# A change to a kernel

A Trainium2 kernel in Tile. Each change is traced through the code before it is run; then its result is given, and at the end why.

## The inputs

From the reference program:

~~~python
D_MODEL = 1024
BATCH = 1
SEQ = 256
DEPTH = 2
CTX_LEN = 256
GRID_W = 64
MLA_HEADS = 8
MLA_NOPE = 64
MLA_ROPE = 32
MLA_V = 64
MLA_QK = MLA_NOPE + MLA_ROPE
Q_LORA = 768
KV_LORA = 256
NA_HEADS = 8
NA_DIM = 64
NA_KH = 8
NA_KW = 16
D_FF = 4 * D_MODEL
N_BRANCH = 2
ROPE_BASE = 10000.0
ROPE_PAIRS = MLA_ROPE // 4
EPS = 1e-6
Q_BLOCK = 128
OFF_CQ = N_BRANCH * D_MODEL
OFF_CKV = OFF_CQ + Q_LORA
OFF_KR = OFF_CKV + KV_LORA
OFF_NA = OFF_KR + MLA_ROPE
IN_COLS = OFF_NA + 3 * NA_HEADS * NA_DIM
kernel_name = "hybrid_mla_natten_dit_trunk"
_drawn_inputs = setup_inputs
def setup_inputs(seed: int = 0) -> dict:
    key = jax.random.key(seed)
    ks = jax.random.split(key, 24)
    L = DEPTH
    gain = lambda k, n: 1.0 + _normal(k, (L, n), 0.1)
    return {
        "x": _normal(ks[0], (BATCH, SEQ, D_MODEL), 1.0),
        "c": _normal(ks[1], (BATCH, D_MODEL), 1.0),
        "ctx": _normal(ks[2], (BATCH, CTX_LEN, D_MODEL), 1.0),
        "c_ctx": _normal(ks[3], (D_MODEL,), 1.0),
        "w_ada": _normal(ks[4], (L, D_MODEL, 6 * D_MODEL), D_MODEL ** -0.5),
        "b_ada": _normal(ks[5], (L, 6 * D_MODEL), 0.02),
        "g_attn": gain(ks[6], D_MODEL),
        "w_in": _normal(ks[7], (L, D_MODEL, IN_COLS), D_MODEL ** -0.5),
        "g_qa": gain(ks[8], Q_LORA),
        "w_uq": _normal(ks[9], (L, Q_LORA, MLA_HEADS * MLA_QK), Q_LORA ** -0.5),
        "g_kva": gain(ks[10], KV_LORA),
        "w_ukv": _normal(ks[11], (L, KV_LORA, MLA_HEADS * (MLA_NOPE + MLA_V)), KV_LORA ** -0.5),
        "g_mla_q": gain(ks[12], MLA_QK),
        "g_mla_k": gain(ks[13], MLA_QK),
        "g_na_q": gain(ks[14], NA_DIM),
        "g_na_k": gain(ks[15], NA_DIM),
        "rpb": _normal(ks[16], (L, NA_HEADS, 2 * NA_KH - 1, 2 * NA_KW - 1), 0.1),
        "w_mla_o": _normal(ks[17], (L, MLA_HEADS * MLA_V, D_MODEL), (MLA_HEADS * MLA_V) ** -0.5),
        "w_na_o": _normal(ks[18], (L, NA_HEADS * NA_DIM, D_MODEL), (NA_HEADS * NA_DIM) ** -0.5),
        "w_out": _normal(ks[19], (L, D_MODEL, D_MODEL), D_MODEL ** -0.5),
        "g_mlp": gain(ks[20], D_MODEL),
        "w_ff1": _normal(ks[21], (L, D_MODEL, D_FF), D_MODEL ** -0.5),
        "w_ff2": _normal(ks[22], (L, D_FF, D_MODEL), D_FF ** -0.5),
    }
def setup_inputs(seed=0):
    import zlib
    import numpy as np
    out = dict(_drawn_inputs(seed))
    spreads = {}
    factors = {'g_attn': 3.37,
     'g_qa': 8.0,
     'g_kva': 3.461,
     'g_mla_q': 8.0,
     'g_mla_k': 8.0,
     'g_na_q': 8.0,
     'g_na_k': 8.0,
     'rpb': 8.0}
    for name, (base, spread) in spreads.items():
        noise = np.random.default_rng([zlib.crc32(name.encode()), seed]).standard_normal(out[name].shape)
        drawn = base * np.exp(spread * noise) if base else spread * noise
        out[name] = __import__('jax').numpy.asarray(drawn.astype(out[name].dtype))
    for name, factor in factors.items():
        out[name] = (out[name] * factor).astype(out[name].dtype)
    return out
~~~

## The kernel

This version passes the check below. Parts that the changes do not touch are left out, as marked.

~~~python
from contextlib import ExitStack
import concourse.bass as bass
import concourse.tile as tile
from concourse import mybir
from concourse._compat import with_exitstack
F32 = mybir.dt.float32
F32R = mybir.dt.float32r
AF = mybir.ActivationFunctionType
ALU = mybir.AluOpType
AX = mybir.AxisListType.X
D = 1024
KD = 8
DEPTH = 2
LC = 256
LX = 256
TT = LC + LX
GW = 64
ROWS = LX // GW
NH = 8
NOPE = 64
RD = 32
HD = 64
QK = NOPE + RD
QL = 768
KVL = 256
DFF = 4096
OFF_CQ = 2 * D
OFF_CKV = OFF_CQ + QL
OFF_KR = OFF_CKV + KVL
OFF_NA = OFF_KR + RD
RW = 31
RPB = 15 * RW
EPS = 1e-6
NRAW, NHL, NTMP = 5, 3, 5
NG0 = 6
CQ = ((0,1,2),(3,4,5),())
NSP = (4, 4, 4)
QSC = float(QK) ** -0.5
NSC = float(HD) ** -0.5
@with_exitstack
def trunk(ctx: ExitStack, tc, t):
    nc = tc.nc
    PSUM = bass.MemoryType.PSUM
    const = ctx.enter_context(tc.tile_pool(name="const", bufs=1))
    wp = ctx.enter_context(tc.tile_pool(name="w", bufs=1))
    act = ctx.enter_context(tc.tile_pool(name="act", bufs=1))
    sp = ctx.enter_context(tc.tile_pool(name="sp", bufs=1))
    pp = ctx.enter_context(tc.tile_pool(name="pp", bufs=1, space=PSUM))
    BANKS = {"A": 2, "B": 3, "C": 2, "D": 1}
    def ps(tag):
        return pp.tile([128, 512], F32, tag="ps" + tag, name="ps" + tag, bufs=BANKS[tag])
    cyc = [0]
    def psx():
        cyc[0] += 1
        return ps("ABCBABC"[cyc[0] % 7])
    ident = const.tile([128, 128], F32, name="ident")
    nc.sync.dma_start(out=ident, in_=t["ident"])
    rev = const.tile([128, 128], F32, name="rev")
    wmask = const.tile([128, GW], F32, name="wmask")
    ropec = const.tile([128, 2, 2, RD], F32, name="ropec")
    ropeq = const.tile([128, DEPTH, 2, 2, RD], F32, name="ropeq")
    gqr = const.tile([128, DEPTH, RD], F32, name="gqr")
    gkr = const.tile([128, DEPTH, RD], F32, name="gkr")
    gcm = const.tile([QK, DEPTH], F32, name="gcm")
    gcn = const.tile([128, DEPTH], F32, name="gcn")
    def bc(ap2d):
        return bass.AP(tensor=ap2d.tensor, offset=ap2d.offset, ap=[[0, 128]] + list(ap2d.ap))
    ones = const.tile([128, 4], F32, name="ones")
    nc.vector.memset(ones[:, 0:1], 1.0 / D)
    nc.vector.memset(ones[:, 1:2], 1.0 / QL)
    nc.vector.memset(ones[:, 2:3], 1.0 / KVL)
    nc.vector.memset(ones[:, 3:4], 1.0)
    mhalf = const.tile([128, 1], F32, name="mhalf")
    nc.vector.memset(mhalf, -0.5)
    NPR = 48 + 8 + 8 + 6 + 2
    prow = [const.tile([NPR, 128], F32, name=f"prow{l}") for l in range(DEPTH)]
    crow = const.tile([16, 128], F32, name="crow")
    pT = const.tile([128, DEPTH, NPR], F32, name="pT")
    cT = const.tile([128, 16], F32, name="cT")
    xT_d = tc.dram_tile([128, KD, TT], F32, name="xT_d")
    g_d = tc.dram_tile([128, 16, TT], F32, name="g_d")
    def mm3(out, sh, sl, mh, ml, first, last):
        nc.tensor.matmul(out, sh, mh, start=first, stop=False)
        nc.tensor.matmul(out, sh, ml, start=False, stop=False)
        nc.tensor.matmul(out, sl, mh, start=False, stop=last)
    def raw_tile():
        return wp.tile([128, 1024], F32, tag="raw", name="raw", bufs=NRAW)
    def hl_tile():
        hi = wp.tile([128, 1024], F32R, tag="whi", name="whi", bufs=NHL)
        lo = wp.tile([128, 1024], F32R, tag="wlo", name="wlo", bufs=NHL)
        return hi, lo
    def v3(tl, k, n):
        return tl[:, : k * n].rearrange("p (k n) -> p k n", k=k)
    def wraw(w, k0, kc, c0, cols, alt=None):
        raw = v3(alt() if alt else raw_tile(), kc, cols)
        nc.sync.dma_start(
            out=raw,
            in_=w[k0 * 128:(k0 + kc) * 128, c0:c0 + cols].rearrange("(k p) f -> p k f", p=128),
        )
        return raw
    def wsplit(src, k, n):
        hi, lo = hl_tile()
        hi, lo = v3(hi, k, n), v3(lo, k, n)
        nc.scalar.activation(out=hi, in_=src, func=AF.Copy)
        nc.vector.tensor_tensor(out=lo, in0=src, in1=hi.bitcast(F32), op=ALU.subtract)
        return hi, lo
    def proj_a(w, k0, kc, f0, nf, moves, cols, evac, bank=None):
        mh, ml = moves
        N = cols.stop - cols.start
        per = 8 // kc
        for f in range(0, nf, per):
            raw = wraw(w, k0, kc, (f0 + f) * 128, per * 128)
            h, lo = wsplit(raw, kc, per * 128)
            for j in range(per):
                fs = slice(j * 128, (j + 1) * 128)
                o = (ps(bank[(f + j) % len(bank)]) if bank else psx())[:, :N]
                for k in range(kc):
                    mm3(o, h[:, k, fs], lo[:, k, fs], mh(k)[:, cols], ml(k)[:, cols], k == 0, k == kc - 1)
# ... lines 119 to 122 left out
    def step(n=1):
        while n and side:
            if next(side[0], side) is side:
                side.pop(0)
            else:
                n -= 1
    def rsqrt(dst, src):
        n = 1
        for d in src.shape[1:]:
            n *= d
        e = mhalf[:, 0:1].to_broadcast([128, n])
        return nc.gpsimd.tensor_tensor(out=dst, in0=src, in1=e, op=ALU.pow)
    silu = const.tile([128, KD, 32], F32, name="silu")
    modT = [const.tile([128, 48, 2], F32, name=f"modT{l}") for l in range(DEPTH)]
    A1 = [const.tile([128, KD, 2], F32, name=f"A1_{l}") for l in range(DEPTH)]
    A2 = [const.tile([128, KD, 2], F32, name=f"A2_{l}") for l in range(DEPTH)]
    G1 = [const.tile([128, KD, 2], F32, name=f"G1_{l}") for l in range(DEPTH)]
    def mod_use(l, j, f, n, m):
        if j in (1, 4):
            go = 48 if j == 1 else 56
            A = (A1 if j == 1 else A2)[l]
            nc.vector.scalar_tensor_tensor(
                out=A[:, f:f + n, :], in0=m, scalar=1.0,
                in1=pT[:, l, go + f:go + f + n].unsqueeze(2).to_broadcast([128, n, 2]),
                op0=ALU.add, op1=ALU.mult)
        if j == 2:
            nc.vector.tensor_scalar(out=G1[l][:, f:f + n, :], in0=m, scalar1=0.5, scalar2=None, op0=ALU.mult)
    def ada_unit(l, j, f, bank="C", alt=None, defer=False, n=2):
        c0 = j * 8 + f
        o = ps(bank)
        for r in range(2):
            raw = wraw(t["w_ada"][l], r * 4, 4, c0 * 128, n * 128, alt)
            for g in range(4):
                k = r * 4 + g
                nc.tensor.matmul(
                    o[32 * g:32 * g + 32, :n * 128], silu[:, k], raw[:, g],
                    start=(r == 0), stop=(r == 1),
                    tile_position=(0, 32 * g),
                )
        s = sp.tile([128, 256], F32, tag="ada", name="ada", bufs=2)
        nc.scalar.activation(out=s[:, :n * 128], in_=o[:, :n * 128], func=AF.Copy)
        def second():
            o2 = ps(bank)
            for b in range(n):
                nc.tensor.transpose(o2[:, b * 128:(b + 1) * 128], s[:, b * 128:(b + 1) * 128], ident)
            m = modT[l][:, c0:c0 + n, :]
            nc.vector.tensor_reduce(
                out=m, in_=o2[:, :n * 128].rearrange("p (b g z) -> p b z g", b=n, g=4)[:, :, 0:2, :],
                op=ALU.add, axis=AX,
            )
            nc.vector.tensor_tensor(
                out=m, in0=m, in1=pT[:, l, c0:c0 + n].unsqueeze(2).to_broadcast([128, n, 2]), op=ALU.add)
            mod_use(l, j, f, n, m)
        if not defer:
            return second()
        ada_late.append(second)
    ada_late = []
    def ada_side(parts, acc):
        for l, j in parts:
            a = acc()
            for k in range(KD):
                raw = wraw(t["w_ada"][l], k, 1, j * D, D)[:, 0]
                for z in range(2):
                    sc = silu[:, k, z:z + 1]
                    if k == 0:
                        nc.vector.tensor_scalar(out=a[:, z], in0=raw, scalar1=sc, scalar2=None, op0=ALU.mult)
                    else:
                        nc.vector.scalar_tensor_tensor(out=a[:, z], in0=raw, scalar=sc, in1=a[:, z],
                                                       op0=ALU.mult, op1=ALU.add)
                yield
            o = ps("C")
            for g in range(4):
                nc.tensor.matmul(o[32 * g:32 * g + 32, :], ones[:, 3:4].to_broadcast([128, 32]),
                                 a[:, g // 2, g % 2 * 512:g % 2 * 512 + 512], start=True, stop=True,
                                 tile_position=(0, 32 * g))
            s = sp.tile([128, TT], F32, tag="tmp", name="ada", bufs=NTMP)
            nc.scalar.activation(out=s, in_=o, func=AF.Copy)
            yield
            o = ps("C")
            for b in range(4):
                nc.tensor.transpose(o[:, b * 128:(b + 1) * 128], s[:, b * 128:(b + 1) * 128], ident)
            m = modT[l][:, j * 8:j * 8 + 8, :]
            o = o.rearrange("p (b z h i) -> p z h b i", b=4, z=2, h=2)[:, :, :, :, 0]
# ... lines 206 to 210 left out
    def r_tok(acc, T, col):
        nt = T // 128
        o = ps("D")
        for i in range(nt):
            nc.tensor.matmul(o[:, i:i + 1], acc[:, i * 128:(i + 1) * 128], ones[:, col:col + 1],
                             start=True, stop=True)
        ms = sp.tile([128, 4], F32, tag="ms", name="ms", bufs=2)
        nc.vector.tensor_scalar(out=ms[:, :nt], in0=o[:, :nt], scalar1=EPS, scalar2=None, op0=ALU.add)
        r = sp.tile([128, 4], F32, tag="rt", name="rt", bufs=4)
        rsqrt(r[:, :nt], ms[:, :nt])
        return r
    def r_bcast(r, T, bank="D"):
        o = ps(bank)
        for i in range(T // 128):
            nc.tensor.matmul(o[:, i * 128:(i + 1) * 128], r[:, i:i + 1].to_broadcast([128, 128]), ident,
                             start=True, stop=True)
        return o
    def sumsq(xT, T):
        acc = sp.tile([128, TT], F32, tag="acc", name="acc", bufs=2)
        for k in range(KD):
            sq = sp.tile([128, TT], F32, tag="tmp", name="sq", bufs=NTMP)
            if k == 0:
                nc.scalar.activation(out=acc[:, :T], in_=xT[:, k, :], func=AF.Square)
            else:
                nc.scalar.activation(out=sq[:, :T], in_=xT[:, k, :], func=AF.Square)
                nc.vector.tensor_tensor(out=acc[:, :T], in0=acc[:, :T], in1=sq[:, :T], op=ALU.add)
        return acc
    def norm_apply(k, xT, R, A, SH, hh, hl, streams):
        T = streams[-1][1].stop
        u = sp.tile([128, TT], F32, tag="tmp", name="u", bufs=NTMP)
        for s, c in streams:
            nc.vector.scalar_tensor_tensor(out=u[:, c], in0=xT[:, k, c], scalar=A[:, k, s:s + 1],
                                           in1=R[:, c], op0=ALU.mult, op1=ALU.mult)
        for s, c in streams:
            nc.scalar.activation(out=hh[:, k, c], in_=u[:, c], func=AF.Identity, bias=SH[:, k, s:s + 1])
        for s, c in streams:
            nc.vector.scalar_tensor_tensor(out=hl[:, k, c], in0=u[:, c], scalar=SH[:, k, s:s + 1],
                                           in1=hh[:, k, c].bitcast(F32), op0=ALU.add, op1=ALU.subtract)
    def atile(tag, T=TT, dt=F32R, n=8):
        a = act.tile([128, 4096], dt, tag=tag, name=tag, bufs=2 if tag in "hG" else 1)
        return a[:, :n * T].rearrange("p (k n) -> p k n", k=n)
    def load_rows(l, eng):
        o = 0
        for src, n in ((t["b_ada"][l], 48), (t["g_attn"][l], 8), (t["g_mlp"][l], 8), (t["g_qa"][l], 6),
                       (t["g_kva"][l], 2)):
            eng.dma_start(out=prow[l][o:o + n, :], in_=src.rearrange("(r q) -> r q", q=128))
            o += n
    def rows_t(l):
        o = ps("D")
        nc.tensor.transpose(o[:, :NPR], prow[l], ident[:NPR, :NPR])
        nc.vector.tensor_copy(pT[:, l, :], o[:, :NPR])
    warm = const.tile([128, 1], F32, name="warm")
# ... lines 263 to 266 left out
    xpool = pre_ctx.enter_context(tc.tile_pool(name="pre", bufs=1))
    xT = xpool.tile([128, KD, TT], F32, name="xT")
    gcm2 = xpool.tile([NOPE, DEPTH], F32, name="gcm2")
    gcn2 = xpool.tile([128, DEPTH], F32, name="gcn2")
    xrow = act.tile([128, 4096], F32, tag="G", name="xrow", bufs=2).rearrange("p (i d) -> p i d", i=4)
    for i in range(4):
        src = t["ctx"] if i < 2 else t["x"]
        nc.sync.dma_start(out=xrow[:, i], in_=src[0, (i % 2) * 128:(i % 2 + 1) * 128, :])
    load_rows(0, nc.scalar)
    o = ps("D")
    nc.tensor.transpose(o[:, :16], crow, ident[:16, :16])
    nc.vector.tensor_copy(cT, o[:, :16])
    nc.vector.memset(silu, 0.0)
    e = const.tile([128, 16], F32, name="e")
    nc.scalar.activation(out=e, in_=cT, func=AF.Exp, scale=-1.0)
    nc.vector.tensor_scalar(out=e, in0=e, scalar1=1.0, scalar2=None, op0=ALU.add)
    nc.vector.reciprocal(out=e, in_=e)
    for z in range(2):
        cs = slice(8 - 8 * z, 16 - 8 * z)
        nc.vector.tensor_tensor(out=silu[:, :, z], in0=cT[:, cs], in1=e[:, cs], op=ALU.mult)
    rows_t(0)
    def late_consts():
        dma = nc.gpsimd.dma_start
        dma(out=gqr, in_=bc(t["g_mla_q"][:, NOPE:QK]))
        dma(out=gkr, in_=bc(t["g_mla_k"][:, NOPE:QK]))
        dma(out=ropec, in_=t["rope"])
        dma(out=gcm[0:NOPE, :], in_=t["g_mla_q"][:, 0:NOPE].rearrange("l d -> d l"))
        dma(out=gcm2, in_=t["g_mla_k"][:, 0:NOPE].rearrange("l d -> d l"))
        for z in (0, HD):
            dma(out=gcn[z:z + HD, :], in_=t["g_na_q"].rearrange("l d -> d l"))
            dma(out=gcn2[z:z + HD, :], in_=t["g_na_k"].rearrange("l d -> d l"))
        dma(out=rev, in_=t["rev"])
        dma(out=wmask, in_=t["wmask"])
        load_rows(1, nc.gpsimd)
        keep, v = tc.keep_in_program_order, nc.vector
        keep(v.memset(gcm[NOPE:QK, :], 1.0))
        keep(v.tensor_scalar(out=gqr, in0=gqr, scalar1=QSC, scalar2=None, op0=ALU.mult))
        keep(v.scalar_tensor_tensor(out=gcm[0:NOPE], in0=gcm[0:NOPE], scalar=QSC, in1=gcm2, op0=ALU.mult, op1=ALU.mult))
        keep(v.scalar_tensor_tensor(out=gcn, in0=gcn, scalar=NSC, in1=gcn2, op0=ALU.mult, op1=ALU.mult))
        for l in range(DEPTH):
            keep(v.tensor_tensor(out=ropeq[:, l].rearrange("p a b d -> p (a b) d"),
                                 in0=ropec.rearrange("p a b d -> p (a b) d"),
                                 in1=gqr[:, l, :].unsqueeze(1).to_broadcast([128, 4, RD]), op=ALU.mult))
    def load_xT(k):
        o = ps("ABBABBAB"[k])
        for i in range(4):
            nc.tensor.transpose(o[:, i * 128:(i + 1) * 128], xrow[:, i, k * 128:(k + 1) * 128], ident)
        if k % 2:
            nc.vector.tensor_copy(xT[:, k, :], o)
        else:
            nc.scalar.activation(out=xT[:, k, :], in_=o, func=AF.Copy)
    for k in range(KD):
        load_xT(k)
    ss0 = const.tile([128, 4], F32, name="ss0")
    for i in range(4):
        junk = xpool.tile([128, D], F32, tag="junk", name="junk", bufs=1)
        nc.scalar.activation(out=junk, in_=xrow[:, i], func=AF.Square, accum_out=ss0[:, i:i + 1])
    nc.vector.tensor_scalar(out=ss0, in0=ss0, scalar1=1.0 / D, scalar2=EPS, op0=ALU.mult, op1=ALU.add)
    r0 = sp.tile([128, 4], F32, tag="rt", name="rt", bufs=4)
    r0_ins = rsqrt(r0, ss0)
    R0p = r_bcast(r0, TT, "A")
    R0 = sp.tile([128, TT], F32, tag="acc", name="R0", bufs=2)
    nc.vector.tensor_copy(R0, R0p)
    spare = act.tile([128, 6144], F32, tag="M", name="spare", bufs=1).rearrange("p (i n) -> p i n", i=6)
    nalt = [0]
    def alt():
        nalt[0] += 1
        return spare[:, nalt[0] % 6]
    both = [(0, slice(0, LC)), (1, slice(LC, TT))]
    fill = []
    def filler(n, bank="C"):
        flush()
        for _ in range(min(n, len(fill))):
            ada_unit(*fill.pop(0), bank, None, True)
    def rms_x(xT, T, n):
        n = min(n, len(fill))
        left = list(range(6))
        if n:
            sp_ = act.tile([128, 6144], F32, tag="M", name="spare", bufs=1).rearrange("p (i n) -> p i n", i=6)
        done = [0]
        def unit():
            pend = list(ada_late)
            ada_late.clear()
            if done[0] < n:
                done[0] += 1
                ada_unit(*fill.pop(0), "C", lambda: sp_[:, left.pop(0)] if left else raw_tile(), True)
            for p in pend:
                p()
        acc = sumsq(xT, T)
        unit()
        unit()
        r = r_tok(acc, T, 0)
        unit()
        R = r_bcast(r, T)
        unit()
        unit()
        return R
    def flush():
        while ada_late:
            ada_late.pop(0)()
    for l in range(DEPTH):
        last = l == DEPTH - 1
        c_lat = slice(LC, TT)
        c_all = slice(0, TT)
        c_q = c_lat if last else c_all
        TQ = c_q.stop - c_q.start
        q0 = c_q.start // 128
        nq = TQ // 128
        w_in = t["w_in"][l]
        SH1, SH2, GT2 = modT[l][:, 0:8, :], modT[l][:, 24:32, :], modT[l][:, 40:48, :]
        if l == 0:
            R = R0
        else:
            R = rms_x(xT, TT, NSP[2])
        hh, hl = atile("h"), atile("h")
        cqp = [ps(b) for b in "AABBBC"]
        groups = ((0, 1), (1, 1), (2, 2), (4, 2), (6, 2)) if l == 0 else ((0, 2), (2, 2), (4, 2), (6, 2))
        def ada2(gi):
            if l == 0 and gi < len(groups):
                k, n = groups[gi]
                ada_unit(0, 1, k, "C", alt, n=n)
                ada_unit(0, 0, k, "D", alt, n=n)
        ada2(0)
        for gi, (k0, n) in enumerate(groups):
            ks = range(k0, k0 + n)
            raws = [wraw(w_in, k, 1, OFF_CQ, QL) for k in ks]
            ada2(gi + 1)
            for k, raw in zip(ks, raws):
                norm_apply(k, xT, R, A1[l], SH1, hh, hl, both)
                wh, wl = wsplit(raw, 1, QL)
                for f in range(6):
                    fs = slice(f * 128, (f + 1) * 128)
                    mm3(cqp[f][:, :TQ], wh[:, 0, fs], wl[:, 0, fs], hh[:, k, c_q], hl[:, k, c_q],
                        k == 0, k == KD - 1)
        if l == 0:
            fill += [(1, j, f) for j in (4,3,5) for f in range(0, 8, 2)]
        if l == 0:
            with tc.issue_after(r0_ins.ins):
                late_consts()
        nc.sync.dma_start(out=xT_d, in_=xT)
        pre_ctx.close()
        ap_ctx = ExitStack()
        ap = ap_ctx.enter_context(tc.tile_pool(name=f"attn{l}", bufs=1))
        ch, cl = atile("G"), atile("G")
        def lat_evac(f, g, src, cols, acc, first):
            n = cols.stop - cols.start
            sq = acc if first else sp.tile([128, TT], F32, tag="tmp", name="sq", bufs=NTMP)
            nc.scalar.activation(out=sq[:, :n], in_=src, func=AF.Square)
            if not first:
                nc.vector.tensor_tensor(out=acc[:, :n], in0=acc[:, :n], in1=sq[:, :n], op=ALU.add)
            nc.scalar.activation(out=ch[:, f, cols], in_=src, func=AF.Copy, scale=g)
            nc.vector.scalar_tensor_tensor(out=cl[:, f, cols], in0=src, scalar=g,
                                           in1=ch[:, f, cols].bitcast(F32), op0=ALU.mult, op1=ALU.subtract)
        acck = sp.tile([128, TT], F32, tag="acc", name="acck", bufs=2)
        def ckv_evac(f, o):
            lat_evac(6 + f, pT[:, l, 70 + f:71 + f], o, c_all, acck, f == 0)
        mqk = act.tile([128, 6144], F32, tag="M", name="mqk", bufs=1)
        mqk = mqk.rearrange("p (t h d) -> p t h d", t=8, h=NH)
        mq, mk = mqk[:, 0:4], mqk[:, 4:8]
        mv = ap.tile([128, 4, NH, HD], F32, tag="v", name="mv", bufs=1)
        kr = ap.tile([128, 4, RD], F32, tag="kr", name="kr", bufs=1)
        krs = ap.tile([128, 4], F32, tag="krs", name="krs", bufs=1)
        def proj_b(load, nk, act_h, act_l, toks, N, evac):
            tiles = [load(i) for i in range(nk)]
            total = sum(len(x[2]) for x in tiles)
            for p0 in range(0, len(toks), 2):
                pair = toks[p0:p0 + 2]
                outs = [ps("A")[:, :N] for _ in pair]
                n = 0
                for wh, wl, ks in tiles:
                    for j, k in enumerate(ks):
                        for o, tk in zip(outs, pair):
                            cs = slice(tk * 128, (tk + 1) * 128)
                            mm3(o, act_h(k)[:, cs], act_l(k)[:, cs], wh[:, j], wl[:, j], n == 0, n == total - 1)
                        n += 1
                for o, tk in zip(outs, pair):
                    evac(tk, o)
        H = lambda k: hh[:, k]
        Lo = lambda k: hl[:, k]
        def loader(w, k0, c0, W, kper, kc):
            def f(i):
                raw = wraw(w, k0 + i * kper, kper, c0, W)
                h, lo = wsplit(raw, kper, W)
                return h, lo, list(range(i * kper, (i + 1) * kper))
            return f
        def small(tag, n=8, bufs=4):
            return sp.tile([128, n], F32, tag=tag, name=tag, bufs=bufs)
        def sqt():
            return sp.tile([128, TT], F32, tag="tmp", name="sq", bufs=NTMP)
        def head_ss(dst, src, n, dim, scale=1.0):
            sq = sqt()[:, :n * dim].rearrange("p (h d) -> p h d", h=n)
            nc.scalar.activation(out=sq, in_=src, func=AF.Square, scale=scale)
            nc.vector.tensor_reduce(out=dst, in_=sq, op=ALU.add, axis=AX)
        def fin_r(dst, ss, dim):
            nc.gpsimd.tensor_scalar(out=ss, in0=ss, scalar1=1.0 / dim, scalar2=EPS, op0=ALU.mult, op1=ALU.add)
            rsqrt(dst, ss)
        def hstat(name):
            return ap.tile([128, 4, NH], F32, name=name)
        def rope(z, tab, lt, n):
            a = sp.tile([128, 256], F32, tag="ro", name="ro", bufs=2)[:, :n * RD].rearrange("p (h d) -> p h d", h=n)
            b = sp.tile([128, 256], F32, tag="ro", name="ro", bufs=2)[:, :n * RD].rearrange("p (h d) -> p h d", h=n)
            cs = tab[:, lt, 0, :].unsqueeze(1).to_broadcast([128, n, RD])
            sn = tab[:, lt, 1, :].unsqueeze(1).to_broadcast([128, n, RD])
            nc.gpsimd.tensor_tensor(out=a, in0=z, in1=cs, op=ALU.mult)
            nc.gpsimd.tensor_tensor(out=b, in0=z, in1=sn, op=ALU.mult)
            for half in range(2):
# ... lines 473 to 477 left out
        def kr_evac(_, o):
            z = sp.tile([128, TT], F32, tag="tmp", name="krT", bufs=NTMP)
            nc.scalar.activation(out=z[:RD, :], in_=o[:RD, :], func=AF.Copy)
            krT.append(z)
        krT = []
        def kr_tok():
            z = krT[0]
            o2 = ps("D")
            for tk in range(4):
                nc.tensor.transpose(o2[:, tk * RD:(tk + 1) * RD], z[:RD, tk * 128:(tk + 1) * 128], ident[:RD, :RD])
            o2 = o2[:, :4 * RD].rearrange("p (t d) -> p t d", t=4)
            sq = sqt()[:, :4 * RD].rearrange("p (t d) -> p t d", t=4)
# ... lines 490 to 495 left out
        accq = sp.tile([128, TT], F32, tag="acc", name="accq", bufs=2)
        def ckv_kr_evac(f, o):
            for q in CQ[f]:
                lat_evac(q, pT[:, l, 64 + q:65 + q], cqp[q][:, :TQ], c_q, accq, q == CQ[0][0])
            (ckv_evac if f < 2 else kr_evac)(f, o)
        proj_a(w_in, 0, KD, OFF_CKV // 128, 3, (H, Lo), c_all, ckv_kr_evac, "CDC")
        rq = r_tok(accq, TQ, 1)
        rk = r_tok(acck, TT, 2)
        def gate_evac(f, o):
            g = sp.tile([128, TT], F32, tag="tmp", name="g", bufs=NTMP)
            nc.scalar.activation(out=g[:, :TQ], in_=o, func=AF.Tanh, scale=0.5)
            nc.scalar.dma_start(out=g_d[:, f, :TQ], in_=g[:, :TQ])
        ngate = [0]
        def gates(n, bank="A"):
            for _ in range(n):
                f = ngate[0]
                proj_a(w_in, 0, KD, f, 1, (H, Lo), c_q, lambda _, o: gate_evac(f, o), bank)
                ngate[0] += 1
        qrs, krr, krz = hstat("qrs"), hstat("krr"), hstat("krz")
        def q_stat(tk):
            fin_r(qrs[:, tk, :], qrs[:, tk, :], QK)
            nc.gpsimd.tensor_scalar(out=qrs[:, tk, :], in0=qrs[:, tk, :], scalar1=rq[:, tk - q0:tk - q0 + 1],
                                    scalar2=0.0, op0=ALU.mult, op1=ALU.add)
        def q_fin(tk):
            z = mq[:, tk, :, NOPE:QK]
            if tk >= 2:
                rope(z, ropeq[:, l], tk - 2, NH)
            else:
                nc.gpsimd.tensor_tensor(out=z, in0=z, in1=gqr[:, l, :].unsqueeze(1).to_broadcast([128, NH, RD]),
                                        op=ALU.mult)
        def k_stat(tk):
            ss = krr[:, tk, :]
            nc.gpsimd.tensor_scalar(out=ss, in0=ss, scalar1=krs[:, tk:tk + 1], scalar2=0.0, op0=ALU.add, op1=ALU.add)
            fin_r(krr[:, tk, :], ss, QK)
            nc.gpsimd.tensor_scalar(out=krz[:, tk, :], in0=krr[:, tk, :], scalar1=rk[:, tk:tk + 1], scalar2=0.0,
                                    op0=ALU.mult, op1=ALU.add)
        for h0, n in ((0, 3), (3, 3), (6, 2)):
            def evac(tk, o):
                dst = mq[:, tk, h0:h0 + n, :]
                nc.scalar.activation(out=dst, in_=o.rearrange("p (h d) -> p h d", h=n), func=AF.Copy)
                head_ss(qrs[:, tk, h0:h0 + n], dst, n, QK, rq[:, tk - q0:tk - q0 + 1])
                if h0 == 6:
                    q_stat(tk)
# ... lines 539 to 543 left out
            def evac(tk, o):
                hs = slice(hf * 4, (hf + 1) * 4)
                src = o.rearrange("p (h d) -> p h d", h=4)
                rs = rk[:, tk:tk + 1]
                dst = mk[:, tk, hs, 0:NOPE]
                nc.vector.tensor_copy(dst, src[:, :, 0:NOPE])
                nc.scalar.activation(out=mv[:, tk, hs, :], in_=src[:, :, NOPE:128], func=AF.Copy, scale=rs)
                head_ss(krr[:, tk, hs], dst, 4, NOPE, rs)
                if hf == 1:
                    k_stat(tk)
            proj_b(loader(t["w_ukv"][l], 0, hf * 512, 512, 2, 1), 1, lambda k: ch[:, 6 + k], lambda k: cl[:, 6 + k],
                   [0, 1, 2, 3], 512, evac)
        def k_fin(tk):
            z = mk[:, tk, :, 0:NOPE]
            nc.gpsimd.tensor_tensor(out=z, in0=z, in1=krz[:, tk, :].unsqueeze(2).to_broadcast([128, NH, NOPE]),
                                    op=ALU.mult)
            nc.gpsimd.tensor_tensor(out=mk[:, tk, :, NOPE:QK], in0=kr[:, tk, :].unsqueeze(1).to_broadcast([128, NH, RD]),
                                    in1=krr[:, tk, :].unsqueeze(2).to_broadcast([128, NH, RD]), op=ALU.mult)
        for tk in range(4):
            k_fin(tk)
        for tk in range(q0, 4):
            q_fin(tk)
        gates(NG0, "B")
        def qk_tile():
            return ap.tile([128, 512], F32R, tag="qk", name="qk", bufs=8)
        def split_ps(hi, lo, src, g=None):
            if g is None:
                nc.scalar.activation(out=hi, in_=src, func=AF.Copy)
                nc.vector.tensor_tensor(out=lo, in0=src, in1=hi.bitcast(F32), op=ALU.subtract)
            else:
                nc.scalar.activation(out=hi, in_=src, func=AF.Copy, scale=g)
                nc.vector.scalar_tensor_tensor(out=lo, in0=src, scalar=g, in1=hi.bitcast(F32),
                                               op0=ALU.mult, op1=ALU.subtract)
        def prep_mla(h):
            o = ps("C")
            for tk in range(q0, 4):
                nc.tensor.transpose(o[:QK, tk * 128:(tk + 1) * 128], mq[:, tk, h, :], ident)
            qh, ql = qk_tile(), qk_tile()
            split_ps(qh[:QK, c_q], ql[:QK, c_q], o[:QK, c_q], gcm[:, l:l + 1])
            o = ps("C")
            for tk in range(4):
                nc.tensor.transpose(o[:QK, tk * 128:(tk + 1) * 128], mk[:, tk, h, :], ident)
            kh, kl = qk_tile(), qk_tile()
            split_ps(kh[:QK, :], kl[:QK, :], o[:QK, :])
            return qh, ql, kh, kl, h
        def score_mla(o, p, tk, K):
            qh, ql, kh, kl, _ = p
            cs = slice(tk * 128, (tk + 1) * 128)
            mm3(o, qh[:QK, cs], ql[:QK, cs], kh[:QK, :K], kl[:QK, :K], True, True)
        def prep_na(hp):
            cs = slice(2 * hp * HD, (2 * hp + 2) * HD)
            o = ps("C")
            for tk in range(q0, 4):
                nc.tensor.transpose(o[:, tk * 128:(tk + 1) * 128], nqk[:, tk, cs], rev if tk >= 2 else ident)
            qh, ql = qk_tile(), qk_tile()
            split_ps(qh[:, c_q], ql[:, c_q], o[:, c_q], gcn[:, l:l + 1])
            o = ps("C")
            for tk in range(4):
                nc.tensor.transpose(o[:, tk * 128:(tk + 1) * 128], nqk[:, 4 + tk, cs], ident)
            kh, kl = qk_tile(), qk_tile()
            split_ps(kh, kl, o)
            biases = []
            for h in (2 * hp, 2 * hp + 1):
                bias = ap.tile([128, 2, ROWS, GW], F32, tag="bias", name="bias", bufs=4)
                for row in range(ROWS):
                    src = bass.AP(tensor=t["rpb"].tensor, offset=(l * NH + h) * RPB + (7 - row) * RW + 15 - (GW - 1),
                                  ap=[[1, GW], [RW, ROWS], [1, GW]])
                    pr = (row % 2) * 64
                    nc.sync.dma_start(out=bias[pr:pr + 64, row // 2], in_=src)
                nc.gpsimd.tensor_tensor(out=bias.rearrange("p a i j -> p (a i) j"),
                                        in0=bias.rearrange("p a i j -> p (a i) j"),
                                        in1=wmask.unsqueeze(1).to_broadcast([128, 2 * ROWS, GW]), op=ALU.add)
                biases.append(bias)
            return qh, ql, kh, kl, biases
        def softmax(o, K, sc=None):
            nm = small("nm", 1)
            nc.vector.tensor_reduce(out=nm, in_=o, op=ALU.max, axis=AX, negate=True)
            pt = ap.tile([128, TT], F32, tag="P", name="P", bufs=4)
            s = small("sm", 1)
            if sc is not None:
                nm2 = small("nm2", 1)
                nc.vector.tensor_tensor(out=nm2, in0=nm, in1=sc, op=ALU.mult)
                nm = nm2
            nc.scalar.activation(out=pt[:, :K], in_=o, func=AF.Exp, bias=nm, scale=1.0 if sc is None else sc,
                                 accum_out=s)
            ri = small("ri", 1)
            nc.vector.reciprocal(out=ri, in_=s)
            nc.vector.tensor_scalar(out=pt[:, :K], in0=pt[:, :K], scalar1=ri, scalar2=None, op0=ALU.mult)
            return pt
        def flip(P, K, perm):
            out = []
            for kp in range(K // 256):
                o = ps("C")
                for kt in range(2):
                    for i, pt in enumerate(P):
                        nc.tensor.transpose(o[:, kt * 256 + i * 128:kt * 256 + (i + 1) * 128],
                                            pt[:, (kp * 2 + kt) * 128:(kp * 2 + kt + 1) * 128], perm if K == TT else ident)
                pT_ = ap.tile([128, 2, 256], F32, tag="PT", name="PT", bufs=4)
                if kp == 0:
                    nc.scalar.activation(out=pT_, in_=o.rearrange("p (a n) -> p a n", a=2), func=AF.Copy)
                else:
                    nc.vector.tensor_copy(pT_, o.rearrange("p (a n) -> p a n", a=2))
                out.append(pT_)
            return out
        groups = ([] if last else [([0, 1], LC, 0)]) + [([2, 3], TT, 1)]
        def mix(yo, st, K, vsel, hp, ta, tb):
            oc = slice(st * 256, (st + 1) * 256)
            nkt = K // 128
            for kt in range(nkt):
                def av(z, tr):
                    return nc.tensor.matmul(
                        yo[z * 64:(z + 1) * 64, oc], vsel(kt, 2 * hp + z), tr[kt // 2][:, kt % 2, :],
                        start=kt == 0, stop=kt == nkt - 1, tile_position=(0, z * 64))
                first = av(1, tb)
                with tc.issue_after(first.ins):
                    av(0, ta)
        def attend_mla(vsel, ev):
            nxt = prep_mla(0)
            for hp in range(NH // 2):
                pa = nxt
                pb = prep_mla(2 * hp + 1)
                yo = ps("D")
                def soft(p, toks, K):
                    P = []
                    for tk in toks:
                        o = ps("B")[:, :K]
                        score_mla(o, p, tk, K)
                        P.append(softmax(o, K, qrs[:, tk, p[4]:p[4] + 1]))
                    return flip(P, K, ident)
                for gi, (toks, K, st) in enumerate(groups):
                    ta = soft(pa, toks, K)
                    if gi == len(groups) - 1 and hp < NH // 2 - 1:
                        nxt = prep_mla(2 * hp + 2)
                    tb = soft(pb, toks, K)
                    mix(yo, st, K, vsel, hp, ta, tb)
                ev(hp, yo[:, c_q])
        def attend_na(vsel, ev):
            nxt = prep_na(0)
            for hp in range(NH // 2):
                qh, ql, kh, kl, biases = nxt
                yo = ps("D")
                def scores(os, tk, K):
                    cs = slice(tk * 128, (tk + 1) * 128)
                    for n, (q_, k_) in enumerate(((qh, kh), (qh, kl), (ql, kh))):
                        for z in range(2):
                            zs = slice(z * HD, (z + 1) * HD)
                            nc.tensor.matmul(os[z], q_[zs, cs], k_[zs, :K], start=n == 0, stop=n == 2)
                for gi, (toks, K, st) in enumerate(groups):
                    P = [[], []]
                    if K == LC:
                        banks = [ps("B") for _ in range(2)]
                        for i, tk in enumerate(toks):
                            os = [b[:, i * LC:(i + 1) * LC] for b in banks]
                            scores(os, tk, K)
                        for i, tk in enumerate(toks):
                            for z in range(2):
                                P[z].append(softmax(banks[z][:, i * LC:(i + 1) * LC], K))
                    else:
                        for tk in toks:
                            os = [ps("B") for _ in range(2)]
                            scores(os, tk, K)
                            for z in range(2):
                                b = biases[z][:, tk - 2].rearrange("p i j -> p (i j)")
                                nc.vector.tensor_tensor(out=os[z][:, LC:TT], in0=os[z][:, LC:TT], in1=b, op=ALU.add)
                                P[z].append(softmax(os[z], K))
                    if gi == len(groups) - 1 and hp < NH // 2 - 1:
                        nxt = prep_na(hp + 1)
                    ta, tb = (flip(p, K, rev) for p in P)
                    mix(yo, st, K, vsel, hp, ta, tb)
                ev(hp, yo[:, c_q])
        yv = act.tile([128, 4096], F32, tag="G", name="yv", bufs=2)
        y1 = yv[:, :2048].rearrange("p (k n) -> p k n", k=4)
        nv = yv[:, 2048:].rearrange("p (t n) -> p t n", t=4)
        def ev_y1(hp, o):
            nc.scalar.activation(out=y1[:, hp, c_q], in_=o, func=AF.Copy)
        attend_mla(lambda kt, h: mv[:, kt, h, :], ev_y1)
        nqk = act.tile([128, 4096], F32, tag="G", name="nqk", bufs=2).rearrange("p (t n) -> p t n", t=8)
        nrs = ap.tile([128, 8, NH], F32, name="nrs")
        def chunk_na(part, half, toks):
            def evac(tk, o):
                cs = slice(half * 256, (half + 1) * 256)
                if part == 2:
                    nc.scalar.activation(out=nv[:, tk, cs], in_=o, func=AF.Copy)
                    return
                i = 4 * part + tk
                nc.scalar.activation(out=nqk[:, i, cs], in_=o, func=AF.Copy)
                head_ss(nrs[:, i, half * 4:half * 4 + 4], nqk[:, i, cs].rearrange("p (h d) -> p h d", h=4), 4, HD)
                if half == 1:
                    fin_r(nrs[:, i, :], nrs[:, i, :], HD)
                    z = nqk[:, i, :].rearrange("p (h d) -> p h d", h=NH)
                    nc.gpsimd.tensor_tensor(out=z, in0=z, in1=nrs[:, i, :].unsqueeze(2).to_broadcast([128, NH, HD]),
                                            op=ALU.mult)
            proj_b(loader(w_in, 0, OFF_NA + part * 512 + half * 256, 256, 4, 8), 2, H, Lo, toks, 256, evac)
            if (part, half) in ((0, 1), (2, 0), (2, 1)):
                step(2)
        if l == 0:
            side.append(ada_side(((0, 2), (0, 4)), lambda: ap.tile([128, 2, D], F32, tag="v", name="ada", bufs=1)))
        for part in (1, 0, 2):
            for half in range(2):
                chunk_na(part, half, list(range(q0, 4)) if part == 0 else [0, 1, 2, 3])
        ym = act.tile([128, 6144], F32R, tag="M", name="ym", bufs=1).rearrange("p (z k n) -> p z k n", z=3, k=4)
        nc.scalar.activation(out=ym[:, 2, :, c_q], in_=y1[:, :, c_q], func=AF.Copy)
        def ev_y2(hp, o):
            nc.scalar.activation(out=ym[:, 0, hp, c_q], in_=o, func=AF.Copy)
            nc.vector.tensor_tensor(out=ym[:, 1, hp, c_q], in0=o, in1=ym[:, 0, hp, c_q].bitcast(F32), op=ALU.subtract)
# ... lines 749 to 753 left out
        po = po_ctx.enter_context(tc.tile_pool(name=f"post{l}", bufs=1))
        xT = po.tile([128, KD, TQ], F32, name="xT")
        gh, gl = atile("h", TQ), atile("h", TQ)
        y1l = po.tile([128, 4096], F32R, tag="fl", name="y1l", bufs=1)[:, :2048].rearrange("p (k n) -> p k n", k=4)
# ... lines 758 to 762 left out
        if l == 0:
            acc1 = lambda: po.tile([128, 2, D], F32, tag="ada", name="ada", bufs=1)
            side.append(ada_side(((0, 3), (0, 5)), acc1))
        for f in range(0, 8, 2):
            if f == 4:
                nc.scalar.dma_start(out=xT, in_=xT_d[:, :, c_q])
            wab = [wsplit(wraw(w_, 0, 4, f * 128, 256), 4, 256) for w_ in (wa, wb)]
            for j in range(2):
                zs = [None, None]
                fs = slice(j * 128, (j + 1) * 128)
                g2 = po.tile([128, 2, TT], F32, tag="g2", name="g2", bufs=2)
                nc.scalar.dma_start(out=g2[:, :, :TQ], in_=g_d[:, f + j:f + j + 9:8, :TQ])
                for b in (0, 1):
                    (h, lo), (yh, yl) = wab[b], ys[b]
                    o = psx()[:, :TQ]
                    for k in range(4):
                        mm3(o, h[:, k, fs], lo[:, k, fs], yh(k), yl(k), k == 0, k == 3)
                    zs[b] = o
                for b in range(2):
                    nc.vector.scalar_tensor_tensor(out=g2[:, b, :TQ], in0=g2[:, b, :TQ], scalar=1.0, in1=zs[b],
                                                   op0=ALU.add, op1=ALU.mult)
                eng = nc.vector if f + j >= 6 else nc.gpsimd
                m = sp.tile([128, TT], F32, tag="tmp", name="m", bufs=NTMP)
                eng.tensor_tensor(out=m[:, :TQ], in0=g2[:, 0, :TQ], in1=g2[:, 1, :TQ], op=ALU.add)
# ... lines 787 to 789 left out
                step()
        streams = [(1, slice(0, LX))] if last else both
        loc = slice(0, TQ)
        def res_add(gate):
            def f_(f, o):
                for s, c in streams:
                    nc.vector.scalar_tensor_tensor(out=xT[:, f, c], in0=o[:, c], scalar=gate[:, f, s:s + 1],
                                                   in1=xT[:, f, c], op0=ALU.mult, op1=ALU.add)
            return f_
# ... lines 799 to 801 left out
        R = rms_x(xT, TQ, NSP[l])
# ... lines 803 to 805 left out
        def ff1(g):
            if g % 2 == 1:
                ah, al = atile("h", TQ), atile("h", TQ)
            else:
                ah = act.tile([128, 4096], F32R, tag="M", name="fa", bufs=1)[:, :8 * TQ].rearrange("p (k n) -> p k n", k=8)
                al = po.tile([128, 4096], F32R, tag="fl", name="fl", bufs=1)[:, :8 * TQ].rearrange("p (k n) -> p k n", k=8)
            def ev(f, o):
                r = sp.tile([128, TT], F32, tag="tmp", name="r", bufs=NTMP)
                nc.scalar.activation(out=r[:, :TQ], in_=o, func=AF.Relu)
                s = sp.tile([128, TT], F32, tag="tmp", name="s", bufs=NTMP)
                nc.vector.tensor_tensor(out=s[:, :TQ], in0=r[:, :TQ], in1=r[:, :TQ], op=ALU.mult)
                nc.scalar.activation(out=ah[:, f, :], in_=s[:, :TQ], func=AF.Copy)
                nc.gpsimd.tensor_tensor(out=al[:, f, :], in0=s[:, :TQ], in1=ah[:, f, :].bitcast(F32), op=ALU.subtract)
            proj_a(t["w_ff1"][l], 0, KD, g * 8, 8, (lambda k: mh[:, k], lambda k: ml[:, k]), loc, ev)
            return ah, al
        if last:
            xo = [po.tile([128, D], F32, tag="xo", name="xo", bufs=2) for _ in range(2)]
        def emit_out(f):
            o = ps("C")
            for i in range(2):
                nc.tensor.transpose(o[:, i * 128:(i + 1) * 128], xT[:, f, i * 128:(i + 1) * 128], ident)
            for i in range(2):
                nc.vector.tensor_copy(xo[i][:, f * 128:(f + 1) * 128], o[:, i * 128:(i + 1) * 128])
                if f % 4 == 3:
                    cs = slice((f - 3) * 128, (f + 1) * 128)
                    (nc.sync, nc.scalar)[i].dma_start(out=t["out"][0, i * 128:(i + 1) * 128, cs], in_=xo[i][:, cs])
        def ff2(g, a):
            add = res_add(GT2)
            def ev(f, o):
                add(f, o)
                if last and g == 3 and f:
                    emit_out(f - 1)
            proj_a(t["w_ff2"][l], g * 8, 8, 0, 8, (lambda k: a[0][:, k], lambda k: a[1][:, k]), loc, ev)
            if last and g == 3:
                emit_out(KD - 1)
        if l == 0:
            side.append(ada_side(((1, 1), (1, 0), (1, 2)), acc1))
        prev = ff1(0)
        for g in range(1, 4):
# ... lines 845 to 852 left out
_INS = ["x", "c", "ctx", "c_ctx", "w_ada", "b_ada", "g_attn", "w_in", "g_qa", "w_uq", "g_kva", "w_ukv",
        "g_mla_q", "g_mla_k", "g_na_q", "g_na_k", "rpb", "w_mla_o", "w_na_o", "w_out", "g_mlp", "w_ff1", "w_ff2"]
def _consts():
# ... lines 856 to 862 left out
    C = np.concatenate([cr, cr, cc, cc], 1)
    S = np.concatenate([sr, -sr, sc, -sc], 1)
# ... lines 865 to 877 left out
def kernel(**inputs):
# ... lines 879 to 887 left out
    for name, a in src.items():
        arrays[f"in_{name}_dram"] = a
        t[name] = nc.dram_tensor(f"in_{name}_dram", a.shape, _mybir.dt.from_np(a.dtype), kind="ExternalInput").ap()
    t["out"] = nc.dram_tensor("out_0_dram", (1, LX, D), F32, kind="ExternalOutput").ap()
# ... lines 892 to 896 left out
~~~

## The check

Each version is built for the chip and then run in the instruction-level simulator with its race detector on. The run must end, and the outputs must be finite and agree with the reference within bounds. A version can fail by a data race, a semaphore race, a deadlock, NaN or inf, wrong values, a read of memory that it has not written, or a refusal by the build. The simulator fills memory that was never written with NaN and refuses most reads of bytes that still belong to an earlier tile. Tile gives a tile its slot at its first write; tiles of one tag take their slots in the order in which the code first writes them, while other ready work may be reordered; a deadlock over slots is found when the kernel is built.

## Change 1, to the kernel above

~~~diff
--- before.py
+++ after.py
@@ -46,13 +46,22 @@
     act = ctx.enter_context(tc.tile_pool(name="act", bufs=1))
     sp = ctx.enter_context(tc.tile_pool(name="sp", bufs=1))
     pp = ctx.enter_context(tc.tile_pool(name="pp", bufs=1, space=PSUM))
-    BANKS = {"A": 2, "B": 3, "C": 2, "D": 1}
+    BANKS = {"A": 3, "C": 2, "D": 1}
     def ps(tag):
+        if tag == "B":
+            if not halves:
+                t2 = psp()
+                halves.extend((t2[:, 0], t2[:, 1]))
+            return halves.pop(0)
         return pp.tile([128, 512], F32, tag="ps" + tag, name="ps" + tag, bufs=BANKS[tag])
+    halves = []
+    def psp():
+        halves.clear()
+        return pp.tile([128, 2, 512], F32, tag="psB", name="psB", bufs=1)
     cyc = [0]
     def psx():
         cyc[0] += 1
-        return ps("ABCBABC"[cyc[0] % 7])
+        return ps("ABACBAC"[cyc[0] % 7])
     ident = const.tile([128, 128], F32, name="ident")
     nc.sync.dma_start(out=ident, in_=t["ident"])
     rev = const.tile([128, 128], F32, name="rev")
@@ -308,7 +317,7 @@
                                  in0=ropec.rearrange("p a b d -> p (a b) d"),
                                  in1=gqr[:, l, :].unsqueeze(1).to_broadcast([128, 4, RD]), op=ALU.mult))
     def load_xT(k):
-        o = ps("ABBABBAB"[k])
+        o = ps("AAABBABA"[k])
         for i in range(4):
             nc.tensor.transpose(o[:, i * 128:(i + 1) * 128], xrow[:, i, k * 128:(k + 1) * 128], ident)
         if k % 2:
@@ -379,7 +388,7 @@
         else:
             R = rms_x(xT, TT, NSP[2])
         hh, hl = atile("h"), atile("h")
-        cqp = [ps(b) for b in "AABBBC"]
+        cqp = [ps("A"), ps("A"), ps("A"), ps("B"), ps("B"), ps("C") if l else ps("C")]
         groups = ((0, 1), (1, 1), (2, 2), (4, 2), (6, 2)) if l == 0 else ((0, 2), (2, 2), (4, 2), (6, 2))
         def ada2(gi):
             if l == 0 and gi < len(groups):
@@ -665,10 +674,11 @@
                 yo = ps("D")
                 def soft(p, toks, K):
                     P = []
-                    for tk in toks:
-                        o = ps("B")[:, :K]
-                        score_mla(o, p, tk, K)
-                        P.append(softmax(o, K, qrs[:, tk, p[4]:p[4] + 1]))
+                    pb_ = psp()
+                    for i, tk in enumerate(toks):
+                        score_mla(pb_[:, i, :K], p, tk, K)
+                    for i, tk in enumerate(toks):
+                        P.append(softmax(pb_[:, i, :K], K, qrs[:, tk, p[4]:p[4] + 1]))
                     return flip(P, K, ident)
                 for gi, (toks, K, st) in enumerate(groups):
                     ta = soft(pa, toks, K)
@@ -687,20 +697,23 @@
                     for n, (q_, k_) in enumerate(((qh, kh), (qh, kl), (ql, kh))):
                         for z in range(2):
                             zs = slice(z * HD, (z + 1) * HD)
-                            nc.tensor.matmul(os[z], q_[zs, cs], k_[zs, :K], start=n == 0, stop=n == 2)
+                            mm = nc.tensor.matmul(os[z], q_[zs, cs], k_[zs, :K], start=n == 0, stop=n == 2)
+                            if n or z:
+                                tc.keep_in_program_order(mm)
                 for gi, (toks, K, st) in enumerate(groups):
                     P = [[], []]
                     if K == LC:
-                        banks = [ps("B") for _ in range(2)]
+                        banks = psp()
                         for i, tk in enumerate(toks):
-                            os = [b[:, i * LC:(i + 1) * LC] for b in banks]
+                            os = [banks[:, z, i * LC:(i + 1) * LC] for z in range(2)]
                             scores(os, tk, K)
                         for i, tk in enumerate(toks):
                             for z in range(2):
-                                P[z].append(softmax(banks[z][:, i * LC:(i + 1) * LC], K))
+                                P[z].append(softmax(banks[:, z, i * LC:(i + 1) * LC], K))
                     else:
                         for tk in toks:
-                            os = [ps("B") for _ in range(2)]
+                            os = psp()
+                            os = [os[:, z] for z in range(2)]
                             scores(os, tk, K)
                             for z in range(2):
                                 b = biases[z][:, tk - 2].rearrange("p i j -> p (i j)")
~~~

### Trace

1. The hunks, in order.
 - `BANKS`/`ps`/`psp`: tag psB changes from three one-bank tiles to one `[128, 2, 512]` F32 tile with `bufs=1`. `ps("B")` now hands out its two halves through the list `halves`. Tag psA goes from 2 to 3 slots.
 - `psx`: the rotation string becomes "ABACBAC".
 - `load_xT`: the bank string becomes "AAABBABA".
 - `cqp`: three A tiles, two B halves and one C (both arms of `ps("C") if l else ps("C")` are the same).
 - `soft`: one `psp()` pair per call, both scores first, then both softmaxes.
 - `attend_na`: `psp()` pairs, and `keep_in_program_order` on five of the six score matmuls.

2. PSUM space. psA takes 3 banks, psC 2, psD 1. The psB tile is 2·512·4 = 4096 bytes per partition, so 2 banks. The total is 8, and the Trainium skill gives 8 banks of 2 KiB per partition, so the pools fit. Each half `t2[:, 0]` is 512 F32 = 2 KiB, exactly one bank, so a matmul into a half stays within one bank.

3. How `ps("B")` hands out slots. With `halves` empty, it calls `psp()`, which clears the list and makes a new tile; both halves go in and the first is popped. The next `ps("B")` pops the second half of the same tile. The third makes another tile. With `bufs=1`, that tile's first write needs the previous tile released, hence every access to both halves of the previous tile finished. Two B tiles live together are therefore safe only if they are the halves of one tile. Question: does every place that holds two B banks at once start with `halves` empty?

4. The first place that holds two is `cqp` at `l == 0`: `ps("B"), ps("B")` in positions 3 and 4. The B calls before it, on the printed lines:
 - The `ps("D")` for `crow`, `rows_t(0)` with D, and `r_bcast(r0, TT, "A")` do not touch B.
 - `load_xT` takes `"AAABBABA"[k]`: k=0 A, 1 A, 2 A, 3 B, 4 B, 5 A, 6 B, 7 A.
 - `psx` is not called yet, and the `ada_unit` calls with banks "C" and "D" come after the `cqp` line.

 Lines 119 to 122 and 263 to 266 are left out; no printed line suggests a B request there, and the count below rests on the printed ones.

5. Running those calls. k=3 makes tile T1 and takes `T1[:, 0]`. k=4 takes `T1[:, 1]`. k=6 finds the list empty, makes T2 and takes `T2[:, 0]`; `halves` is left as `[T2[:, 1]]`. T2's first write, the k=6 transposes, waits for the copies of k=3 and k=4, which closes without trouble. T2 then owns the only psB slot.

6. At `cqp`, position 3 pops `T2[:, 1]`. Position 4 finds the list empty, calls `psp()`, makes T3 and takes `T3[:, 0]`. So `cqp[3]` lies in T2 and `cqp[4]` in T3, and both are accumulators that must be live from k=0 to k=7. T3 has no slot until T2 is released.

7. When can T2 be released? Its accessors include all `mm3(cqp[f][:, :TQ], ...)` with f=3 for k = 0 to 7, and the reads in `lat_evac(q, ..., cqp[q][:, :TQ], ...)` for q=3, reached through `CQ = ((0,1,2),(3,4,5),())` in the evacuation of f=1. T3's first write is the k=0 `mm3` with f=4. In code order it precedes f=3 of k=1.

8. Could reordering rescue it by running all eight k steps of `cqp[3]` ahead of `cqp[4]`? Each k makes `wh, wl = wsplit(raw, 1, QL)`, from tags whi and wlo with `NHL = 3` slots. The pair of k=0 is read by f=4 (`wh[:, 0, fs]`), so it stays live until T3's matmul runs. The same holds for k=1 and k=2. Those three pairs fill all three slots; the pair of k=3 cannot be written. Then `cqp[3]` cannot receive its k=3 product, cannot finish at k=7 and cannot be evacuated. T2 is never released, T3 never gets its slot, and the weights of k=0 are never released. The cycle closes on every schedule.

9. Could the old half be treated as free, so that T3 overwrites `T2[:, 1]` and gives wrong data? `cqp[3]` is a view of T2, so its accesses count as T2's; the release depends on all of them. The outcome is a wait, not an overwrite.

10. `cqp[0..2]` use three A tiles of three. `R0p` and the last `load_xT` A tiles are read by copies issued earlier, so those slots come free. `cqp[5]` holds one C of two, and the two `ada2` units use the other C and D one after another. This part closes.

11. Attention: `soft` calls `psp()`, writes both halves, then softmaxes both and flips through C before the next pair. `prep_mla` uses C only, so the single slot is freed by earlier instructions. In `attend_na`, `os = psp()` per token: both softmaxes read it before the next token's first write. A half left over from `gates(NG0, "B")` would be dropped by `halves.clear()`, leaving its tile with a finite set of readers. No cycle arises here.

12. `scores`: two row halves (`zs` 0:64 and 64:128) write to `os[0]` and `os[1]`, different banks, so the row-tile conflict in the Trainium skill's PSUM page does not arise. In the K == LC case, two tokens share a bank in disjoint columns, each `start` clearing bits for the whole bank; token 0 is complete before token 1 starts, provided order holds.

13. `psx`: "ABACBAC" has no two neighbouring B's (nor across the wrap, C to A), so the `zs` pairs hold at most one B half. In `proj_a` each `o` is evacuated in turn. That closes.

14. Weighing. Space, bank shapes, attention pairs and `psx` hold. The odd count of three B's in `load_xT` leaves a half behind, so the two B accumulators of `cqp` straddle two tiles of a one-slot tag at layer 0. That is met on every schedule, before any value is produced, and would be found when the slots are allocated during the build. The forecast is a deadlock over psB, tied to the three weight slots.

Verdict before the run: it deadlocks (chance of passing: 4 in 100).

### Result

The version deadlocked.

~~~text
DeadlockException: Deadlock detected!
Tile psB_210 (needed by I-307, InstMatmult from kernel.py::92) is waiting for a slot of tag 'psB' (without tag= or offset=, a tile's tag is its name) of pool 'pp' (bufs=1); all of that tag's slots are held by psB_173.
Tile whi_458 (needed by I-460, InstActivation from kernel.py::113) is waiting for a slot of tag 'whi' (without tag= or offset=, a tile's tag is its name) of pool 'w' (bufs=3); all of that tag's slots are held by whi_291, whi_359, whi_429.
Tile raw_676 (needed by I-677, InstDMACopy from kernel.py::105) is waiting for a slot of tag 'raw' (without tag= or offset=, a tile's tag is its name) of pool 'w' (bufs=5); all of that tag's slots are held by raw_383, raw_480, raw_482, raw_579, raw_581.
If the tiles on a line above must be live at the same time, raise bufs= for their tag or give some of them another tag.
  line 905, in kernel: with _tile.TileContext(nc) as tc:
~~~

## Trying a fix

Steps 5 to 8 found it: psB_210 is T3, which serves cqp[4], and psB_173 is T2, held through cqp[3]. The three whi tiles are the pairs for k = 0 to 2. The repair must take both accumulators from one fresh pair, whatever `halves` holds.

~~~diff
--- before.py
+++ after.py
@@ -389,5 +389,6 @@
             R = rms_x(xT, TT, NSP[2])
         hh, hl = atile("h"), atile("h")
-        cqp = [ps("A"), ps("A"), ps("A"), ps("B"), ps("B"), ps("C") if l else ps("C")]
+        cqb = psp()
+        cqp = [ps("A"), ps("A"), ps("A"), cqb[:, 0], cqb[:, 1], ps("C")]
         groups = ((0, 1), (1, 1), (2, 2), (4, 2), (6, 2)) if l == 0 else ((0, 2), (2, 2), (4, 2), (6, 2))
         def ada2(gi):
~~~

`psp()` drops any half left by `load_xT` at layer 0 or by `psx` at layer 1, so both accumulators share one tile that waits only for earlier copies. Space stays at 8 banks. Attention already takes pairs through `psp()`, and no printed `psx` pair holds two B halves. The remaining risk is a fault hidden behind the build failure, in the score order under `keep_in_program_order` or in left-out lines; a pass is likelier. Chance of passing: 85 in 100.

The patched version passed the check.

The pass confirms that one fresh pair under `cqp[3]` and `cqp[4]` removes the cycle; the patched version was not run on a chip. The patch cures the fault and gives up only a stale half. "waits only for earlier copies" fails at layer 1, where `res_add` reads `psx` halves through `scalar_tensor_tensor`; the calls of `ff2`, which evacuates through `res_add`, are in left-out lines (845 to 852). An even B count in `load_xT` could also mend layer 0, which no run tested.

## Why change 1 failed

Two PSUM halves can be live together only if they belong to one tile of the one-slot tag: Tile gives a slot to a tile, and a tile keeps it until all uses of both its halves are over. The rule follows from `bufs=1` and the list in `ps`. Before the change, three separate one-bank B slots served the three B entries of `"AABBBC"`.

On a chip. The build stops while the instructions are being ordered, so no program exists and nothing reaches a chip.

The trace in hindsight. The forecast of a deadlock was right, and steps 5, 6 and 8 decided it. Step 4 rested partly on left-out lines (119 to 122, 263 to 266). A one-slot tag has a single holder whatever the count, but the wait at an `mm3` matmul, and the pass once both accumulators come from one pair, agree with its odd count.

Step 12 left the order of token 0 and token 1, in the lines of `scores`, as a proviso. The failing build settles nothing there; the patched version keeps those lines and passed. The lines behind steps 2, 11 and 13 are likewise unchanged in it.

To carry over. When separate slots become halves of one shared tile handed out from a list, count the takes since the list was last cleared before each place that holds two halves at once, or start that place on a fresh pair; an odd count leaves a stale half, and the pair then straddles two tiles of a one-slot tag.
